# A change to a kernel

A Trainium2 kernel in Tile. Each change is traced through the code before it is run; then its result is given, and at the end why.

## The reference

~~~python
import jax, jax.numpy as jnp
from jax import lax
import numpy as np
D_MODEL = 1024
BATCH = 1
SEQ = 512
DEPTH = 1
CONV_WIDTH = D_MODEL
CONV_K = 3
RET_HEADS = 4
RET_QK_DIM = D_MODEL // RET_HEADS
RET_V_DIM = 2 * RET_QK_DIM
RET_QK = RET_HEADS * RET_QK_DIM
RET_V = RET_HEADS * RET_V_DIM
CHUNK = 128
ROPE_BASE = 10000.0
D_FF = -(-8 * D_MODEL // (3 * 256)) * 256
EPS = 1e-6
IN_SIZES = (CONV_WIDTH, CONV_WIDTH, CONV_WIDTH, RET_QK, RET_QK, RET_V, RET_V, D_MODEL, D_MODEL)
N_IN = sum(IN_SIZES)
kernel_name = "hybrid_shortconv_retention_gated_block"
def rmsnorm(x, g):
    xf = x.astype(jnp.float32)
    y = xf * lax.rsqrt(jnp.mean(xf * xf, axis=-1, keepdims=True) + EPS)
    return (y * g.astype(jnp.float32)).astype(x.dtype)
def rotary(t):
    s, d = t.shape[1], t.shape[-1]
    pos = jnp.arange(s, dtype=jnp.float32)
    freqs = ROPE_BASE ** (-jnp.arange(0, d, 2, dtype=jnp.float32) / d)
    ang = pos[:, None] * freqs[None, :]
    cos = jnp.cos(ang)[None, :, None, :]
    sin = jnp.sin(ang)[None, :, None, :]
    t1, t2 = t[..., : d // 2], t[..., d // 2:]
    return jnp.concatenate([t1 * cos - t2 * sin, t1 * sin + t2 * cos], axis=-1)
def retention_chunkwise(q, k, v, log_gamma, strict):
    b, h, s, dk = q.shape
    dv = v.shape[-1]
    n_chunks = s // CHUNK
    def chunks(t):
        return jnp.moveaxis(t.reshape(b, h, n_chunks, CHUNK, t.shape[-1]), 2, 0)
    idx = jnp.arange(CHUNK, dtype=jnp.float32)
    diff = idx[:, None] - idx[None, :]
    mask = (diff > 0) if strict else (diff >= 0)
    lg = log_gamma[:, None, None]
    intra_decay = jnp.where(mask[None], jnp.exp(jnp.maximum(diff, 0.0)[None] * lg), 0.0)
    xi = jnp.exp((idx + 1.0)[None, :] * log_gamma[:, None])[..., None]
    zeta = jnp.exp((CHUNK - 1.0 - idx)[None, :] * log_gamma[:, None])[..., None]
    chunk_decay = jnp.exp(CHUNK * log_gamma)[:, None, None]
    def step(state, qkv):
        qc, kc, vc = qkv
        scores = jnp.einsum('bhcd,bhmd->bhcm', qc, kc) * intra_decay
        inner = jnp.einsum('bhcm,bhme->bhce', scores, vc)
        cross = jnp.einsum('bhcd,bhde->bhce', qc, state) * xi
        state = chunk_decay * state + jnp.einsum('bhcd,bhce->bhde', kc * zeta, vc)
        return state, inner + cross
    state0 = jnp.zeros((b, h, dk, dv), jnp.float32)
    _, out = lax.scan(step, state0, (chunks(q), chunks(k), chunks(v)))
    return jnp.moveaxis(out, 0, 2).reshape(b, h, s, dv)
def setup_inputs(seed: int = 0) -> dict:
    key = jax.random.key(seed)
    ks = jax.random.split(key, 16)
    f32 = jnp.float32
    def normal(k, shape, scale):
        return jax.random.normal(k, shape, f32) * scale
    def gain(k, shape):
        return 1.0 + 0.05 * jax.random.normal(k, shape, f32)
    base_logit = jnp.log(2.0 ** (5.0 + jnp.arange(RET_HEADS, dtype=f32)) - 1.0)
    return {
        "x": jax.random.normal(ks[0], (BATCH, SEQ, D_MODEL), f32),
        "g_mix": gain(ks[1], (DEPTH, D_MODEL)),
        "w_in": normal(ks[2], (DEPTH, D_MODEL, N_IN), D_MODEL ** -0.5),
        "w_conv": normal(ks[3], (DEPTH, CONV_K, CONV_WIDTH), CONV_K ** -0.5),
        "dec_f": base_logit[None] + 0.01 * jax.random.normal(ks[4], (DEPTH, RET_HEADS), f32),
        "dec_b": base_logit[None] + 0.01 * jax.random.normal(ks[5], (DEPTH, RET_HEADS), f32),
        "g_ret": gain(ks[6], (DEPTH, RET_V)),
        "w_a_out": normal(ks[7], (DEPTH, CONV_WIDTH, D_MODEL), CONV_WIDTH ** -0.5),
        "w_r_out": normal(ks[8], (DEPTH, RET_V, D_MODEL), RET_V ** -0.5),
        "w_o": normal(ks[9], (DEPTH, D_MODEL, D_MODEL), D_MODEL ** -0.5),
        "g_ffn": gain(ks[10], (DEPTH, D_MODEL)),
        "w_ff_gate": normal(ks[11], (DEPTH, D_MODEL, D_FF), D_MODEL ** -0.5),
        "w_ff_up": normal(ks[12], (DEPTH, D_MODEL, D_FF), D_MODEL ** -0.5),
        "w_ff_down": normal(ks[13], (DEPTH, D_FF, D_MODEL), D_FF ** -0.5),
        "g_final": gain(ks[14], (D_MODEL,)),
    }
def reference(x, g_mix, w_in, w_conv, dec_f, dec_b, g_ret, w_a_out, w_r_out, w_o,
              g_ffn, w_ff_gate, w_ff_up, w_ff_down, g_final):
    b, s, _ = x.shape
    dt = x.dtype
    split_points = [int(p) for p in np.cumsum(IN_SIZES)[:-1]]
    for l in range(DEPTH):
        h = rmsnorm(x, g_mix[l])
        proj = h @ w_in[l]
        xc, gb, gc, q, k, v, g_sw, gate_a, gate_r = jnp.split(proj, split_points, axis=-1)
        u = gc * xc
        u_pad = jnp.pad(u, ((0, 0), (CONV_K // 2, CONV_K // 2), (0, 0)))
        conv = u_pad[:, 0:s] * w_conv[l, 0]
        for tap in range(1, CONV_K):
            conv = conv + u_pad[:, tap:tap + s] * w_conv[l, tap]
        y_a = (gb * conv) @ w_a_out[l]
        qf = rotary(q.reshape(b, s, RET_HEADS, RET_QK_DIM).astype(jnp.float32)) * (RET_QK_DIM ** -0.5)
        kf = rotary(k.reshape(b, s, RET_HEADS, RET_QK_DIM).astype(jnp.float32))
        vf = v.reshape(b, s, RET_HEADS, RET_V_DIM).astype(jnp.float32)
        qf, kf, vf = (jnp.transpose(t, (0, 2, 1, 3)) for t in (qf, kf, vf))
        lg_f = jax.nn.log_sigmoid(dec_f[l].astype(jnp.float32))
        lg_b = jax.nn.log_sigmoid(dec_b[l].astype(jnp.float32))
        ret_f = retention_chunkwise(qf, kf, vf, lg_f, strict=False)
        ret_b = jnp.flip(retention_chunkwise(jnp.flip(qf, 2), jnp.flip(kf, 2), jnp.flip(vf, 2),
                                             lg_b, strict=True), 2)
        ret = ret_f + ret_b
        mu = jnp.mean(ret, axis=-1, keepdims=True)
        var = jnp.mean(jnp.square(ret - mu), axis=-1, keepdims=True)
        ret = (ret - mu) * lax.rsqrt(var + EPS)
        ret = jnp.transpose(ret, (0, 2, 1, 3)).reshape(b, s, RET_V) * g_ret[l].astype(jnp.float32)
        y_r = (ret.astype(dt) * jax.nn.silu(g_sw)) @ w_r_out[l]
        merged = jax.nn.sigmoid(gate_a) * y_a + jax.nn.sigmoid(gate_r) * y_r
        x = x + merged @ w_o[l]
        h2 = rmsnorm(x, g_ffn[l])
        x = x + (jax.nn.silu(h2 @ w_ff_gate[l]) * (h2 @ w_ff_up[l])) @ w_ff_down[l]
    return rmsnorm(x, g_final)
_drawn_inputs = setup_inputs
def setup_inputs(seed=0):
    import zlib
    import numpy as np
    out = dict(_drawn_inputs(seed))
    spreads = {}
    factors = {'g_ret': 3.725}
    for name, (base, spread) in spreads.items():
        noise = np.random.default_rng([zlib.crc32(name.encode()), seed]).standard_normal(out[name].shape)
        drawn = base * np.exp(spread * noise) if base else spread * noise
        out[name] = __import__('jax').numpy.asarray(drawn.astype(out[name].dtype))
    for name, factor in factors.items():
        out[name] = (out[name] * factor).astype(out[name].dtype)
    return out
~~~

## The kernel

This version passes the check below.

~~~python
from contextlib import ExitStack
import numpy as np
import concourse.bacc as bacc
import concourse.bass as bass
import concourse.tile as tile
from concourse import mybir
from concourse._compat import with_exitstack
from concourse.bass_utils import run_bass_kernel_spmd
from concourse.masks import make_identity
F32 = mybir.dt.float32
F32R = mybir.dt.float32r
AF = mybir.ActivationFunctionType
ALU = mybir.AluOpType
P = 128
D = 1024
S = 512
KD = D // P
NB = S // P
HEADS = 4
QK = 256
VD = 512
FF = 2816
NFB = FF // P
EPS = 1e-6
C_XC, C_GB, C_GC, C_Q, C_K, C_V, C_G, C_GA, C_GR = (
    0, 1024, 2048, 3072, 4096, 5120, 7168, 9216, 10240)
O_GMIX, O_GFFN, O_GRET, O_CONV, O_DEC, N_COLS = 0, 8, 16, 32, 56, 64
FF_PARTS = ((0, 12), (12, 10))
CH = 2048
def plan():
    out = []
    def wide(name, c):
        out.append((name, c))
    def a(name, col):
        out.append((name, 0, 8, col, 256))
    def b(name, row, nk, col, nc):
        out.append((name, row, nk, col, nc))
    def v(h):
        for r in (0, 512):
            b("w_in", r, 4, C_V + h * VD, 512)
    def g(h):
        for r in (0, 512):
            b("w_in", r, 4, C_G + h * VD, 512)
    def qk(h):
        a("w_in", C_Q + h * QK)
        a("w_in", C_K + h * QK)
    def wr(h):
        for c in (0, 512):
            b("w_r_out", h * VD, 4, c, 512)
    def mix(s):
        for c in (C_XC, C_GC, C_GB):
            a("w_in", c + s * 256)
    v(0), qk(0), g(0)
    for h in range(HEADS - 1):
        qk(h + 1), v(h + 1), wr(h), g(h + 1)
    mix(0), mix(1), wr(3), mix(2), mix(3)
    for j in range(4):
        a("w_in", C_GR + j * 256)
    for j in range(4):
        a("w_in", C_GA + j * 256)
        a("w_a_out", j * 256)
    for j in range(4):
        a("w_o", j * 256)
    for k0, n in FF_PARTS:
        for j in range(n // 2):
            a("w_ff_gate", (k0 + 2 * j) * P)
            a("w_ff_up", (k0 + 2 * j) * P)
        if n == 12:
            for c in (0, 512):
                for k in range(0, n, 4):
                    b("w_ff_down", (k0 + k) * P, 4, c, 512)
        else:
            for k in range(0, n - 2, 4):
                for c in (0, 512):
                    b("w_ff_down", (k0 + k) * P, 4, c, 512)
            b("w_ff_down", (k0 + n - 2) * P, 2, 0, 1024)
    return out
PLAN = plan()
@with_exitstack
def block_kernel(ctx: ExitStack, tc: tile.TileContext, xT, wpack, cols, rot, g_final, out):
    nc = tc.nc
    const = ctx.enter_context(tc.tile_pool(name="const", bufs=1))
    big = ctx.enter_context(tc.tile_pool(name="big", bufs=14))
    stage = ctx.enter_context(tc.tile_pool(name="stage", bufs=2))
    wpool = ctx.enter_context(tc.tile_pool(name="wpool", bufs=5))
    tmp = ctx.enter_context(tc.tile_pool(name="tmp", bufs=6))
    upool = ctx.enter_context(tc.tile_pool(name="upool", bufs=2))
    small = ctx.enter_context(tc.tile_pool(name="small", bufs=4))
    psum = ctx.enter_context(tc.tile_pool(name="psum", bufs=8, space=bass.MemoryType.PSUM))
    def bigtile(dt=F32, n=4):
        return big.tile([P, n, 512], dt, tag="big", name="big", padded_shape=[P, 4, 512])
    def t512(dt=F32):
        return tmp.tile([P, 512], dt, tag="t512", name="t512")
    def bank():
        return psum.tile([P, 512], F32, tag="bank", name="bank")
    def split(src, hi, lo, scale=None):
        if scale is None:
            nc.scalar.copy(hi, src)
            nc.vector.tensor_tensor(out=lo, in0=src, in1=hi.bitcast(F32), op=ALU.subtract)
        else:
            nc.scalar.activation(hi, src, AF.Copy, scale=scale)
            nc.vector.scalar_tensor_tensor(
                out=lo, in0=src, scalar=scale, in1=hi.bitcast(F32),
                op0=ALU.mult, op1=ALU.subtract)
    pos = [0]
    ready = []
    def prefetch(pieces=1):
        i = pos[0]
        if i >= len(PLAN):
            return
        pos[0] += 1
        st = stage.tile([P, CH], F32, tag="stage", name="stage")
        n = CH // 2
        hs, ls = [], []
        step = CH // pieces
        for c in range(pieces):
            nc.sync.dma_start(st[:, c * step:(c + 1) * step], wpack[i][:, c * step:(c + 1) * step])
        for half in range(2):
            hi = wpool.tile([P, n], F32R, tag="whi", name="whi")
            lo = wpool.tile([P, n], F32R, tag="wlo", name="wlo")
            hs.append(hi)
            ls.append(lo)
            for c in range(max(1, pieces // 2)):
                m = n // max(1, pieces // 2)
                sl = slice(c * m, (c + 1) * m)
                split(st[:, half * n + c * m:half * n + (c + 1) * m], hi[:, sl], lo[:, sl])
        ready.append((hs, ls))
    class Chunk:
        def __init__(self):
            if not ready:
                prefetch()
            (self.hs, self.ls) = ready.pop(0)
            _, _, self.nk, _, self.nc = PLAN[pos[0] - len(ready) - 1]
            prefetch()
        def w(self, k, c0, n):
            per = self.nk // 2
            hi, lo = self.hs[k // per], self.ls[k // per]
            o = (k % per) * self.nc + c0
            return hi[:, o:o + n], lo[:, o:o + n]
    def mm3(ps, left, right, first, last):
        (lh, ll), (rh, rl) = left, right
        nc.tensor.matmul(ps, lh, rh, start=first, stop=False)
        nc.tensor.matmul(ps, lh, rl, start=False, stop=False)
        nc.tensor.matmul(ps, ll, rh, start=False, stop=last)
    def act_pair(tiles, k, sl=slice(0, S)):
        hi, lo = tiles
        return hi[k // 4][:, k % 4, sl], lo[k // 4][:, k % 4, sl]
    def feature_major(rhs, evict, block0=0):
        c = Chunk()
        for m in range(2):
            ps = bank()
            for k in range(8):
                mm3(ps, c.w(k, m * P, P), act_pair(rhs, k), k == 0, k == 7)
            evict(block0 + m, ps)
    def token_major(lhs, evict):
        pss = [bank() for _ in range(NB)]
        for half in range(2):
            c = Chunk()
            for k in range(4):
                kk = half * 4 + k
                for nb in range(NB):
                    mm3(pss[nb], act_pair(lhs, kk, slice(nb * P, (nb + 1) * P)),
                        c.w(k, 0, 512), kk == 0, kk == 7)
        for nb in range(NB):
            evict(nb, pss[nb])
    cols_sb = const.tile([P, N_COLS], F32, name="cols_sb")
    nc.scalar.dma_start(cols_sb, cols)
    gmix = cols_sb[:, O_GMIX:O_GMIX + 8]
    gffn = cols_sb[:, O_GFFN:O_GFFN + 8]
    gret = cols_sb[:, O_GRET:O_GRET + 16]
    wconv = cols_sb[:, O_CONV:O_CONV + 24]
    xg = ([bigtile(F32R), bigtile(F32R)], [bigtile(F32R), bigtile(F32R)])
    xs = [bigtile(), bigtile()]
    for k in range(0, 8, 2):
        nc.scalar.dma_start(xs[k // 4][:, k % 4:k % 4 + 2, :], xT[:, k:k + 2, :])
        if k == 0:
            prefetch(4)
    prefetch(2)
    ident = const.tile([P, P], F32, name="ident")
    make_identity(nc, ident)
    ones = const.tile([P, P], F32, name="ones")
    nc.vector.memset(ones, 1.0)
    ones_r = const.tile([P, 2], F32R, name="ones_r")
    nc.vector.tensor_copy(ones_r, ones[:, 0:2])
    mhalf = const.tile([P, 8], F32, name="mhalf")
    nc.gpsimd.memset(mhalf, -0.5)
    rcs = const.tile([P, 2, 512], F32, name="rcs")
    nc.scalar.dma_start(rcs, rot)
    class SumSq:
        def __init__(self):
            self.acc = None
        def add(self, src):
            sq = t512()
            nc.scalar.activation(sq, src, AF.Square)
            if self.acc is None:
                self.acc = upool.tile([P, 512], F32, tag="sumsq", name="sumsq", bufs=1)
                nc.vector.tensor_copy(self.acc, sq)
            else:
                nc.vector.tensor_tensor(out=self.acc, in0=self.acc, in1=sq, op=ALU.add)
        def split(self):
            self.hi, self.lo = t512(F32R), t512(F32R)
            split(self.acc, self.hi, self.lo)
        def rstd_tokens(self):
            ps = bank()
            for nb in range(NB):
                sl = slice(nb * P, (nb + 1) * P)
                nc.tensor.matmul(ps[:, 2 * nb:2 * nb + 2], self.hi[:, sl], ones_r, start=True, stop=False)
                nc.tensor.matmul(ps[:, 2 * nb:2 * nb + 2], self.lo[:, sl], ones_r, start=False, stop=True)
            r = small.tile([P, NB], F32, tag="rtok", name="rtok", bufs=2)
            v = small.tile([P, NB], F32, tag="rtokv", name="rtokv", bufs=2)
            nc.vector.tensor_scalar(
                out=v, in0=ps[:, 0:2 * NB].rearrange("p (n two) -> p n two", two=2)[:, :, 0],
                scalar1=1.0 / D, scalar2=EPS, op0=ALU.mult, op1=ALU.add)
            nc.gpsimd.tensor_tensor(out=r, in0=v, in1=mhalf[:, 0:NB], op=ALU.pow)
            self.diag = t512()
            for nb in range(NB):
                nc.vector.tensor_scalar_mul(self.diag[:, nb * P:(nb + 1) * P], ident, r[:, nb:nb + 1])
            return r
        def rstd_row(self):
            ps = bank()
            nc.tensor.matmul(ps, ones, self.diag, start=True, stop=True)
            return ps
    ss = SumSq()
    for k in range(8):
        src = xs[k // 4][:, k % 4, :]
        split(src, xg[0][k // 4][:, k % 4, :], xg[1][k // 4][:, k % 4, :], gmix[:, k:k + 1])
    for k in range(8):
        ss.add(xs[k // 4][:, k % 4, :])
    ss.split()
    dec = cols_sb[:, O_DEC:O_DEC + 8]
    lw = const.tile([P, 6, 8], F32, name="lw")
    nc.vector.tensor_scalar_mul(lw[:, 0], dec, -1.0)
    nc.vector.tensor_tensor(out=lw[:, 0], in0=lw[:, 0], in1=dec, op=ALU.min)
    nc.vector.memset(lw[:, 1], float(np.float32(np.e)))
    nc.gpsimd.tensor_tensor(out=lw[:, 2], in0=lw[:, 1], in1=lw[:, 0], op=ALU.pow)
    nc.vector.tensor_scalar_add(lw[:, 3], lw[:, 2], 2.0)
    nc.vector.reciprocal(lw[:, 3], lw[:, 3])
    nc.vector.tensor_tensor(out=lw[:, 2], in0=lw[:, 2], in1=lw[:, 3], op=ALU.mult)
    nc.vector.tensor_tensor(out=lw[:, 3], in0=lw[:, 2], in1=lw[:, 2], op=ALU.mult)
    nc.vector.tensor_scalar(out=lw[:, 4], in0=lw[:, 3], scalar1=1.0 / 19, scalar2=1.0 / 17,
                            op0=ALU.mult, op1=ALU.add)
    for j in range(15, 0, -2):
        nc.vector.tensor_tensor(out=lw[:, 4], in0=lw[:, 4], in1=lw[:, 3], op=ALU.mult)
        nc.vector.tensor_scalar_add(lw[:, 4], lw[:, 4], 1.0 / j)
    nc.vector.scalar_tensor_tensor(out=lw[:, 4], in0=lw[:, 2], scalar=2.0, in1=lw[:, 4],
                                   op0=ALU.mult, op1=ALU.mult)
    lgam = const.tile([P, 8], F32, name="lgam")
    nc.vector.tensor_scalar_min(lgam, dec, 0.0)
    nc.vector.tensor_tensor(out=lgam, in0=lgam, in1=lw[:, 4], op=ALU.subtract)
    nc.vector.tensor_scalar_mul(lgam[:, 4:8], lgam[:, 4:8], -1.0)
    delta_i = big.tile([P, 896], mybir.dt.int32, tag="big", name="delta_i", padded_shape=[P, 2048])
    nc.gpsimd.iota(delta_i, pattern=[[1, 896]], base=-384, channel_multiplier=-1)
    delta = const.tile([P, 896], F32, name="delta")
    nc.vector.tensor_copy(delta, delta_i)
    def decay(h):
        scr = big.tile([P, 896], F32, tag="big", name="scr", padded_shape=[P, 2048])
        tab = upool.tile([P, 896], F32, tag="decay", name="decay", bufs=1)
        nc.vector.tensor_scalar(out=scr, in0=delta, scalar1=0.0, scalar2=lgam[:, 4 + h:5 + h],
                                op0=ALU.min, op1=ALU.mult)
        nc.vector.tensor_scalar(out=tab, in0=delta, scalar1=0.0, scalar2=lgam[:, h:h + 1],
                                op0=ALU.max, op1=ALU.mult)
        nc.vector.tensor_tensor(out=scr, in0=scr, in1=tab, op=ALU.add)
        nc.scalar.activation(tab, scr, AF.Exp)
        return tab
    rtok = [None]
    def do_v():
        vv = (bigtile(F32R), bigtile(F32R))
        def ev(nb, ps):
            split(ps, vv[0][:, nb, :], vv[1][:, nb, :], rtok[0][:, nb:nb + 1])
        return vv, ev
    def do_g():
        sg = bigtile()
        def ev(nb, ps):
            s = t512()
            nc.scalar.activation(s, ps, AF.Sigmoid, scale=rtok[0][:, nb:nb + 1])
            nc.vector.scalar_tensor_tensor(out=sg[:, nb, :], in0=ps, scalar=rtok[0][:, nb:nb + 1],
                                           in1=s, op0=ALU.mult, op1=ALU.mult)
        return sg, ev
    def do_qk():
        t = (bigtile(F32R), bigtile(F32R))
        for j in range(2):
            pss = {}
            feature_major(xg, lambda m, ps: pss.__setitem__(m, ps))
            cos, sin = rcs[:, 0, :], rcs[:, 1, :]
            for i, (c1, c2, op) in enumerate(((cos, sin, ALU.subtract), (sin, cos, ALU.add))):
                a, b = t512(), t512()
                nc.vector.tensor_tensor(out=a, in0=pss[0], in1=c1, op=ALU.mult)
                nc.vector.tensor_tensor(out=b, in0=pss[1], in1=c2, op=ALU.mult)
                nc.vector.tensor_tensor(out=a, in0=a, in1=b, op=op)
                split(a, t[0][:, 2 * j + i, :], t[1][:, 2 * j + i, :])
        return t
    def do_scores(h, qk):
        tab = decay(h)
        p = (bigtile(F32R), bigtile(F32R))
        for mb in range(NB):
            ps = bank()
            for d in range(2):
                sl = slice(mb * P, (mb + 1) * P)
                mm3(ps, (qk[0][:, 2 + d, sl], qk[1][:, 2 + d, sl]), (qk[0][:, d, :], qk[1][:, d, :]),
                    d == 0, d == 1)
            t = t512()
            o = (3 - mb) * P
            nc.vector.scalar_tensor_tensor(out=t, in0=ps, scalar=QK ** -0.5, in1=tab[:, o:o + 512],
                                           op0=ALU.mult, op1=ALU.mult)
            split(t, p[0][:, mb, :], p[1][:, mb, :])
        return p
    def do_pv(p, vv, sg):
        t = bigtile()
        for nb in range(NB):
            ps = bank()
            sl = slice(nb * P, (nb + 1) * P)
            for mb in range(NB):
                mm3(ps, (p[0][:, mb, sl], p[1][:, mb, sl]), (vv[0][:, mb, :], vv[1][:, mb, :]),
                    mb == 0, mb == NB - 1)
            st = small.tile([P, 6], F32, tag="bnst", name="bnst")
            mv = small.tile([P, 4], F32, tag="bnmv", name="bnmv")
            nc.vector.bn_stats(st, ps)
            nc.vector.bn_aggr(mv[:, 0:2], st)
            nc.vector.tensor_scalar_add(mv[:, 2:3], mv[:, 1:2], EPS)
            nc.gpsimd.tensor_tensor(out=mv[:, 3:4], in0=mv[:, 2:3], in1=mhalf[:, 0:1], op=ALU.pow)
            nc.vector.tensor_scalar(out=t[:, nb, :], in0=ps, scalar1=mv[:, 0:1], scalar2=mv[:, 3:4],
                                    op0=ALU.subtract, op1=ALU.mult)
            nc.vector.tensor_tensor(out=t[:, nb, :], in0=t[:, nb, :], in1=sg[:, nb, :], op=ALU.mult)
        return t
    def do_t(h, t):
        yr = (bigtile(F32R), bigtile(F32R))
        for eb in range(4):
            ps = bank()
            for nb in range(NB):
                nc.tensor.transpose(ps[:, nb * P:(nb + 1) * P], t[:, nb, eb * P:(eb + 1) * P], ident)
            g = gret[:, 4 * h + eb:4 * h + eb + 1]
            split(ps, yr[0][:, eb, :], yr[1][:, eb, :], g)
        return yr
    yacc = [bigtile(), bigtile()]
    def do_wr(h, yr):
        for half in range(2):
            c = Chunk()
            for m in range(4):
                ps = bank()
                for k in range(4):
                    mm3(ps, c.w(k, m * P, P), (yr[0][:, k, :], yr[1][:, k, :]), k == 0, k == 3)
                dst = yacc[half][:, m, :]
                if h == 0:
                    nc.scalar.copy(dst, ps)
                else:
                    nc.vector.tensor_tensor(out=dst, in0=ps, in1=dst, op=ALU.add)
    z = ([None, None], [None, None])
    r2b = const.tile([P, 512], F32, name="r2b")
    rrow = const.tile([P, 512], F32, name="rrow")
    def do_mix(s, between=None):
        if s % 2 == 0:
            for i in range(2):
                z[i][s // 2] = bigtile(F32R)
        us = []
        def ev_x(m, ps):
            a = t512()
            nc.vector.tensor_tensor(out=a, in0=ps, in1=r2b, op=ALU.mult)
            us.append(a)
        feature_major(xg, ev_x)
        if between:
            between()
        cv = []
        def ev_c(m, ps):
            b = 2 * s + m
            u = upool.tile([P, 514], F32, tag="u", name="u")
            nc.vector.memset(u[:, 0:1], 0.0)
            nc.vector.memset(u[:, 513:514], 0.0)
            nc.vector.tensor_tensor(out=u[:, 1:513], in0=ps, in1=us[m], op=ALU.mult)
            c = t512()
            nc.scalar.activation(c, u[:, 0:512], AF.Copy, scale=wconv[:, 3 * b:3 * b + 1])
            for tap in (1, 2):
                nc.vector.scalar_tensor_tensor(
                    out=c, in0=u[:, tap:tap + 512], scalar=wconv[:, 3 * b + tap:3 * b + tap + 1],
                    in1=c, op0=ALU.mult, op1=ALU.add)
            nc.vector.tensor_tensor(out=c, in0=c, in1=rrow, op=ALU.mult)
            cv.append(c)
        feature_major(xg, ev_c)
        def ev_b(m, ps):
            b = 2 * s + m
            c = cv[m]
            nc.vector.tensor_tensor(out=c, in0=ps, in1=c, op=ALU.mult)
            split(c, z[0][b // 4][:, b % 4, :], z[1][b // 4][:, b % 4, :])
        feature_major(xg, ev_b)
    vv, ev = do_v()
    pend = []
    token_major(xg, lambda nb, ps: pend.append((nb, ps)))
    rtok[0] = ss.rstd_tokens()
    for nb, ps in pend:
        ev(nb, ps)
    ps = ss.rstd_row()
    nc.scalar.copy(rrow, ps)
    nc.vector.tensor_tensor(out=r2b, in0=rrow, in1=rrow, op=ALU.mult)
    nc.vector.tensor_tensor(out=rcs[:, 0, :], in0=rcs[:, 0, :], in1=rrow, op=ALU.mult)
    nc.vector.tensor_tensor(out=rcs[:, 1, :], in0=rcs[:, 1, :], in1=rrow, op=ALU.mult)
    qk = do_qk()
    sg, ev = do_g()
    token_major(xg, ev)
    for h in range(HEADS):
        p = do_scores(h, qk)
        if h < HEADS - 1:
            qk = do_qk()
            t = do_pv(p, vv, sg)
            vv, ev = do_v()
            token_major(xg, ev)
            yr = do_t(h, t)
            do_wr(h, yr)
            sg, ev = do_g()
            token_major(xg, ev)
        else:
            do_mix(0)
            t = do_pv(p, vv, sg)
            box = []
            do_mix(1, lambda: box.append(do_t(h, t)))
            do_wr(h, box[0])
            do_mix(2)
            do_mix(3)
    def ev_gr(b, ps):
        a = t512()
        nc.vector.tensor_tensor(out=a, in0=ps, in1=rrow, op=ALU.mult)
        nc.scalar.activation(a, a, AF.Sigmoid)
        y = yacc[b // 4][:, b % 4, :]
        nc.vector.tensor_tensor(out=y, in0=y, in1=a, op=ALU.mult)
    for j in range(4):
        feature_major(xg, ev_gr, 2 * j)
    mt = ([bigtile(F32R), bigtile(F32R)], [bigtile(F32R), bigtile(F32R)])
    for j in range(4):
        sa = []
        def ev_ga(b, ps):
            a = t512()
            nc.vector.tensor_tensor(out=a, in0=ps, in1=rrow, op=ALU.mult)
            nc.scalar.activation(a, a, AF.Sigmoid)
            sa.append(a)
        feature_major(xg, ev_ga, 2 * j)
        def ev_ya(b, ps):
            a = sa[b % 2]
            nc.vector.tensor_tensor(out=a, in0=ps, in1=a, op=ALU.mult)
            nc.vector.tensor_tensor(out=a, in0=a, in1=yacc[b // 4][:, b % 4, :], op=ALU.add)
            split(a, mt[0][b // 4][:, b % 4, :], mt[1][b // 4][:, b % 4, :])
        feature_major(z, ev_ya, 2 * j)
    xs = [bigtile(), bigtile()]
    for k in range(2):
        nc.sync.dma_start(xs[k], xT[:, 4 * k:4 * k + 4, :])
    x1g = ([bigtile(F32R), bigtile(F32R)], [bigtile(F32R), bigtile(F32R)])
    ss = SumSq()
    def ev_o(b, ps):
        x1 = xs[b // 4][:, b % 4, :]
        nc.vector.tensor_tensor(out=x1, in0=ps, in1=x1, op=ALU.add)
        split(x1, x1g[0][b // 4][:, b % 4, :], x1g[1][b // 4][:, b % 4, :], gffn[:, b:b + 1])
        ss.add(x1)
    for j in range(4):
        feature_major(mt, ev_o, 2 * j)
    ss.split()
    act = [None] * 6
    def ev_gate(b, ps, box):
        a, s = t512(), t512()
        nc.vector.tensor_tensor(out=a, in0=ps, in1=rrow, op=ALU.mult)
        nc.scalar.activation(s, a, AF.Sigmoid)
        nc.vector.tensor_tensor(out=a, in0=a, in1=s, op=ALU.mult)
        nc.vector.tensor_tensor(out=a, in0=a, in1=rrow, op=ALU.mult)
        box.append(a)
    def ev_up(b, ps, box):
        a = box[b % 2]
        nc.vector.tensor_tensor(out=a, in0=ps, in1=a, op=ALU.mult)
        split(a, act[b // 4][:, b % 4, :], act[3 + b // 4][:, b % 4, :])
    def pair(j):
        if j % 2 == 0:
            act[j // 2], act[3 + j // 2] = bigtile(F32R), bigtile(F32R)
        box = []
        feature_major(x1g, lambda b, ps: ev_gate(b, ps, box), 2 * j)
        feature_major(x1g, lambda b, ps: ev_up(b, ps, box), 2 * j)
    def pair_first():
        act[0], act[3] = bigtile(F32R), bigtile(F32R)
        gp, box = [], []
        feature_major(x1g, lambda b, ps: gp.append((b, ps)), 0)
        ss.rstd_tokens()
        up = []
        feature_major(x1g, lambda b, ps: up.append((b, ps)), 0)
        nc.scalar.copy(rrow, ss.rstd_row())
        for b, ps in gp:
            ev_gate(b, ps, box)
        for b, ps in up:
            ev_up(b, ps, box)
    y = [bigtile(), bigtile()]
    def residual():
        for half in range(2):
            for nb in range(NB):
                ps = bank()
                for j in range(4):
                    nc.tensor.transpose(ps[:, j * P:(j + 1) * P], xs[half][:, j, nb * P:(nb + 1) * P], ident)
                nc.scalar.copy(y[half][:, nb, :], ps)
    def down_mm(c, k, half_col, nb, ps, kk, n):
        hi, lo = act[kk // 4], act[3 + kk // 4]
        sl = slice(nb * P, (nb + 1) * P)
        mm3(ps, (hi[:, kk % 4, sl], lo[:, kk % 4, sl]), c.w(k, half_col, 512), kk == 0, kk == n - 1)
    pair_first()
    pair(1)
    residual()
    for j in range(2, 6):
        pair(j)
    for half in range(2):
        pss = [bank() for _ in range(NB)]
        for kc in range(3):
            c = Chunk()
            for k in range(4):
                for nb in range(NB):
                    down_mm(c, k, 0, nb, pss[nb], 4 * kc + k, 12)
        for nb in range(NB):
            nc.vector.tensor_tensor(out=y[half][:, nb, :], in0=pss[nb], in1=y[half][:, nb, :], op=ALU.add)
    for j in range(5):
        pair(j)
    gf = const.tile([P, D], F32, name="gf")
    nc.sync.dma_start(gf, g_final)
    pss = [[bank() for _ in range(NB)] for _ in range(2)]
    for kc in range(2):
        for half in range(2):
            c = Chunk()
            for k in range(4):
                for nb in range(NB):
                    down_mm(c, k, 0, nb, pss[half][nb], 4 * kc + k, 10)
    c = Chunk()
    for nb in range(NB):
        ac = small.tile([P, 6], F32, tag="fin", name="fin")
        for half in range(2):
            for k in range(2):
                down_mm(c, k, half * 512, nb, pss[half][nb], 8 + k, 10)
            yt = y[half][:, nb, :]
            nc.vector.tensor_tensor(out=yt, in0=pss[half][nb], in1=yt, op=ALU.add)
            sq = t512()
            nc.scalar.activation(sq, yt, AF.Square, accum_out=ac[:, half:half + 1])
        nc.vector.tensor_tensor(out=ac[:, 2:3], in0=ac[:, 0:1], in1=ac[:, 1:2], op=ALU.add)
        nc.vector.tensor_scalar(out=ac[:, 3:4], in0=ac[:, 2:3], scalar1=1.0 / D, scalar2=EPS,
                                op0=ALU.mult, op1=ALU.add)
        nc.gpsimd.tensor_tensor(out=ac[:, 4:5], in0=ac[:, 3:4], in1=mhalf[:, 0:1], op=ALU.pow)
        for half in range(2):
            yt = y[half][:, nb, :]
            sl = slice(half * 512, (half + 1) * 512)
            nc.vector.scalar_tensor_tensor(out=yt, in0=yt, scalar=ac[:, 4:5], in1=gf[:, sl],
                                           op0=ALU.mult, op1=ALU.mult)
            nc.sync.dma_start(out[nb * P:(nb + 1) * P, sl], yt)
def pack_weights(arrays):
    out = np.empty((len(PLAN), P, CH), np.float32)
    for i, (name, row, nk, col, ncol) in enumerate(PLAN):
        blk = arrays[name][row:row + nk * P, col:col + ncol]
        out[i] = blk.reshape(nk, P, ncol).transpose(1, 0, 2).reshape(P, CH)
    return out
def rotation():
    pos = np.arange(S, dtype=np.float32)
    e = -np.arange(0, QK, 2, dtype=np.float32) / np.float32(QK)
    freqs = np.power(np.float64(10000.0), e.astype(np.float64)).astype(np.float32)
    ang = (freqs[:, None] * pos[None, :]).astype(np.float64)
    return np.stack([np.cos(ang), np.sin(ang)], axis=1).astype(np.float32)
def by_partition(v, n):
    return v.reshape(n, P).T
def kernel(**inputs):
    a = {k: np.asarray(v) for k, v in inputs.items()}
    w = {k: a[k][0] for k in ("w_in", "w_a_out", "w_r_out", "w_o", "w_ff_gate", "w_ff_up", "w_ff_down")}
    cols = np.concatenate([
        by_partition(a["g_mix"][0], 8), by_partition(a["g_ffn"][0], 8), by_partition(a["g_ret"][0], 16),
        a["w_conv"][0].reshape(3, 8, P).transpose(2, 1, 0).reshape(P, 24),
        np.broadcast_to(np.concatenate([a["dec_f"][0], a["dec_b"][0]])[None], (P, 8)),
    ], axis=1)
    arrays = {
        "xT": np.ascontiguousarray(a["x"][0].T.reshape(KD, P, S).transpose(1, 0, 2)),
        "wpack": pack_weights(w),
        "cols": np.ascontiguousarray(cols),
        "rot": rotation(),
        "g_final": np.ascontiguousarray(np.broadcast_to(a["g_final"][None], (P, D))),
    }
    nc = bacc.Bacc("TRN2", target_bir_lowering=False, num_devices=1)
    args = [nc.dram_tensor(n, v.shape, F32, kind="ExternalInput").ap() for n, v in arrays.items()]
    args.append(nc.dram_tensor("y", (S, D), F32, kind="ExternalOutput").ap())
    with tile.TileContext(nc) as tc:
        block_kernel(tc, *args)
    r = run_bass_kernel_spmd(nc, [arrays], core_ids=[0])
    return r.results[0]["y"].reshape(1, S, D)
~~~

## The check

Each version is built for the chip and then run in the instruction-level simulator with its race detector on. The run must end, and the outputs must be finite and agree with the reference within bounds. A version can fail by a data race, a semaphore race, a deadlock, NaN or inf, wrong values, a read of memory that it has not written, or a refusal by the build. The simulator fills memory that was never written with NaN and refuses most reads of bytes that still belong to an earlier tile. Tile gives a tile its slot at its first write; tiles of one tag take their slots in the order in which the code first writes them, while other ready work may be reordered; a deadlock over slots is found when the kernel is built.

## Change 1, to the kernel above

~~~diff
--- before.py
+++ after.py
@@ -24,9 +24,10 @@
 EPS = 1e-6
 C_XC, C_GB, C_GC, C_Q, C_K, C_V, C_G, C_GA, C_GR = (
     0, 1024, 2048, 3072, 4096, 5120, 7168, 9216, 10240)
-O_GMIX, O_GFFN, O_GRET, O_CONV, O_DEC, N_COLS = 0, 8, 16, 32, 56, 64
+O_GMIX, O_GFFN, O_GRET, O_CONV, N_COLS = 0, 8, 16, 32, 56
 FF_PARTS = ((0, 12), (12, 10))
 CH = 2048
+WARM = 8
 def plan():
     out = []
     def wide(name, c):
@@ -70,14 +71,15 @@
                 for k in range(0, n, 4):
                     b("w_ff_down", (k0 + k) * P, 4, c, 512)
         else:
-            for k in range(0, n - 2, 4):
-                for c in (0, 512):
-                    b("w_ff_down", (k0 + k) * P, 4, c, 512)
-            b("w_ff_down", (k0 + n - 2) * P, 2, 0, 1024)
+            for c in (0, 512):
+                b("w_ff_down", k0 * P, 4, c, 512)
+            b("w_ff_down", (k0 + 4) * P, 2, 0, 1024)
+            for c in (0, 512):
+                b("w_ff_down", (k0 + 6) * P, 4, c, 512)
     return out
 PLAN = plan()
 @with_exitstack
-def block_kernel(ctx: ExitStack, tc: tile.TileContext, xT, wpack, cols, rot, g_final, out):
+def block_kernel(ctx: ExitStack, tc: tile.TileContext, xT, wpack, cols, decs, rot, g_final, out):
     nc = tc.nc
     const = ctx.enter_context(tc.tile_pool(name="const", bufs=1))
     big = ctx.enter_context(tc.tile_pool(name="big", bufs=14))
@@ -104,7 +106,7 @@
                 op0=ALU.mult, op1=ALU.subtract)
     pos = [0]
     ready = []
-    def prefetch(pieces=1):
+    def prefetch(pieces=1, loads=None, splits=None):
         i = pos[0]
         if i >= len(PLAN):
             return
@@ -115,6 +117,8 @@
         step = CH // pieces
         for c in range(pieces):
             nc.sync.dma_start(st[:, c * step:(c + 1) * step], wpack[i][:, c * step:(c + 1) * step])
+            if loads:
+                loads(c)
         for half in range(2):
             hi = wpool.tile([P, n], F32R, tag="whi", name="whi")
             lo = wpool.tile([P, n], F32R, tag="wlo", name="wlo")
@@ -124,6 +128,8 @@
                 m = n // max(1, pieces // 2)
                 sl = slice(c * m, (c + 1) * m)
                 split(st[:, half * n + c * m:half * n + (c + 1) * m], hi[:, sl], lo[:, sl])
+                if splits:
+                    splits(half * max(1, pieces // 2) + c)
         ready.append((hs, ls))
     class Chunk:
         def __init__(self):
@@ -152,40 +158,52 @@
             for k in range(8):
                 mm3(ps, c.w(k, m * P, P), act_pair(rhs, k), k == 0, k == 7)
             evict(block0 + m, ps)
-    def token_major(lhs, evict):
+    def token_major(lhs, evict, before=None):
         pss = [bank() for _ in range(NB)]
         for half in range(2):
             c = Chunk()
             for k in range(4):
                 kk = half * 4 + k
+                if before:
+                    before(kk)
                 for nb in range(NB):
                     mm3(pss[nb], act_pair(lhs, kk, slice(nb * P, (nb + 1) * P)),
                         c.w(k, 0, 512), kk == 0, kk == 7)
         for nb in range(NB):
             evict(nb, pss[nb])
+    ones = const.tile([P, P], F32, name="ones")
+    nc.vector.memset(ones, 1.0)
+    ones_r = const.tile([P, 2], F32R, name="ones_r")
+    nc.scalar.copy(ones_r, ones[:, 0:2])
+    warm = bank()
+    for _ in range(WARM):
+        nc.tensor.matmul(warm[:, 0:P], ones, ones, start=True, stop=True)
     cols_sb = const.tile([P, N_COLS], F32, name="cols_sb")
-    nc.scalar.dma_start(cols_sb, cols)
     gmix = cols_sb[:, O_GMIX:O_GMIX + 8]
     gffn = cols_sb[:, O_GFFN:O_GFFN + 8]
     gret = cols_sb[:, O_GRET:O_GRET + 16]
     wconv = cols_sb[:, O_CONV:O_CONV + 24]
     xg = ([bigtile(F32R), bigtile(F32R)], [bigtile(F32R), bigtile(F32R)])
     xs = [bigtile(), bigtile()]
-    for k in range(0, 8, 2):
-        nc.scalar.dma_start(xs[k // 4][:, k % 4:k % 4 + 2, :], xT[:, k:k + 2, :])
+    def load_x(k, n=1):
         if k == 0:
-            prefetch(4)
+            nc.sync.dma_start(cols_sb, cols)
+        nc.sync.dma_start(xs[k // 4][:, k % 4:k % 4 + n, :], xT[:, k:k + n, :])
+    def split_x(k):
+        split(xs[k // 4][:, k % 4, :], xg[0][k // 4][:, k % 4, :], xg[1][k // 4][:, k % 4, :],
+              gmix[:, k:k + 1])
+    prefetch(4, load_x, split_x)
+    for k in (4, 6):
+        load_x(k, 2)
+    for k in range(4, 8):
+        split_x(k)
+    rcs = const.tile([P, 2, 512], F32, name="rcs")
     prefetch(2)
+    nc.sync.dma_start(rcs, rot)
     ident = const.tile([P, P], F32, name="ident")
     make_identity(nc, ident)
-    ones = const.tile([P, P], F32, name="ones")
-    nc.vector.memset(ones, 1.0)
-    ones_r = const.tile([P, 2], F32R, name="ones_r")
-    nc.vector.tensor_copy(ones_r, ones[:, 0:2])
     mhalf = const.tile([P, 8], F32, name="mhalf")
     nc.gpsimd.memset(mhalf, -0.5)
-    rcs = const.tile([P, 2, 512], F32, name="rcs")
-    nc.scalar.dma_start(rcs, rot)
     class SumSq:
         def __init__(self):
             self.acc = None
@@ -222,12 +240,10 @@
             return ps
     ss = SumSq()
     for k in range(8):
-        src = xs[k // 4][:, k % 4, :]
-        split(src, xg[0][k // 4][:, k % 4, :], xg[1][k // 4][:, k % 4, :], gmix[:, k:k + 1])
-    for k in range(8):
         ss.add(xs[k // 4][:, k % 4, :])
     ss.split()
-    dec = cols_sb[:, O_DEC:O_DEC + 8]
+    dec = upool.tile([P, 8], F32, tag="sumsq", name="dec", bufs=1, padded_shape=[P, 512])
+    nc.sync.dma_start(dec, decs)
     lw = const.tile([P, 6, 8], F32, name="lw")
     nc.vector.tensor_scalar_mul(lw[:, 0], dec, -1.0)
     nc.vector.tensor_tensor(out=lw[:, 0], in0=lw[:, 0], in1=dec, op=ALU.min)
@@ -254,7 +270,7 @@
     nc.vector.tensor_copy(delta, delta_i)
     def decay(h):
         scr = big.tile([P, 896], F32, tag="big", name="scr", padded_shape=[P, 2048])
-        tab = upool.tile([P, 896], F32, tag="decay", name="decay", bufs=1)
+        tab = upool.tile([P, 896], F32, tag="decay", name="decay", bufs=1, padded_shape=[P, D])
         nc.vector.tensor_scalar(out=scr, in0=delta, scalar1=0.0, scalar2=lgam[:, 4 + h:5 + h],
                                 op0=ALU.min, op1=ALU.mult)
         nc.vector.tensor_scalar(out=tab, in0=delta, scalar1=0.0, scalar2=lgam[:, h:h + 1],
@@ -276,11 +292,13 @@
             nc.vector.scalar_tensor_tensor(out=sg[:, nb, :], in0=ps, scalar=rtok[0][:, nb:nb + 1],
                                            in1=s, op0=ALU.mult, op1=ALU.mult)
         return sg, ev
-    def do_qk():
+    def do_qk(between=None):
         t = (bigtile(F32R), bigtile(F32R))
         for j in range(2):
             pss = {}
             feature_major(xg, lambda m, ps: pss.__setitem__(m, ps))
+            if between and j == 0:
+                between()
             cos, sin = rcs[:, 0, :], rcs[:, 1, :]
             for i, (c1, c2, op) in enumerate(((cos, sin, ALU.subtract), (sin, cos, ALU.add))):
                 a, b = t512(), t512()
@@ -382,17 +400,16 @@
             split(c, z[0][b // 4][:, b % 4, :], z[1][b // 4][:, b % 4, :])
         feature_major(xg, ev_b)
     vv, ev = do_v()
-    pend = []
-    token_major(xg, lambda nb, ps: pend.append((nb, ps)))
-    rtok[0] = ss.rstd_tokens()
-    for nb, ps in pend:
-        ev(nb, ps)
-    ps = ss.rstd_row()
-    nc.scalar.copy(rrow, ps)
-    nc.vector.tensor_tensor(out=r2b, in0=rrow, in1=rrow, op=ALU.mult)
-    nc.vector.tensor_tensor(out=rcs[:, 0, :], in0=rcs[:, 0, :], in1=rrow, op=ALU.mult)
-    nc.vector.tensor_tensor(out=rcs[:, 1, :], in0=rcs[:, 1, :], in1=rrow, op=ALU.mult)
-    qk = do_qk()
+    def before_v(kk):
+        if kk == 7:
+            rtok[0] = ss.rstd_tokens()
+    token_major(xg, ev, before_v)
+    def row_x():
+        nc.scalar.copy(rrow, ss.rstd_row())
+        for i in range(2):
+            nc.vector.tensor_tensor(out=rcs[:, i, :], in0=rcs[:, i, :], in1=rrow, op=ALU.mult)
+        nc.vector.tensor_tensor(out=r2b, in0=rrow, in1=rrow, op=ALU.mult)
+    qk = do_qk(row_x)
     sg, ev = do_g()
     token_major(xg, ev)
     for h in range(HEADS):
@@ -489,9 +506,11 @@
                     nc.tensor.transpose(ps[:, j * P:(j + 1) * P], xs[half][:, j, nb * P:(nb + 1) * P], ident)
                 nc.scalar.copy(y[half][:, nb, :], ps)
     def down_mm(c, k, half_col, nb, ps, kk, n):
+        down_part(c, k, half_col, 512, nb, ps, kk, n)
+    def down_part(c, k, c0, cn, nb, ps, kk, n):
         hi, lo = act[kk // 4], act[3 + kk // 4]
         sl = slice(nb * P, (nb + 1) * P)
-        mm3(ps, (hi[:, kk % 4, sl], lo[:, kk % 4, sl]), c.w(k, half_col, 512), kk == 0, kk == n - 1)
+        mm3(ps, (hi[:, kk % 4, sl], lo[:, kk % 4, sl]), c.w(k, c0, cn), kk == 0, kk == n - 1)
     pair_first()
     pair(1)
     residual()
@@ -508,35 +527,52 @@
             nc.vector.tensor_tensor(out=y[half][:, nb, :], in0=pss[nb], in1=y[half][:, nb, :], op=ALU.add)
     for j in range(5):
         pair(j)
-    gf = const.tile([P, D], F32, name="gf")
+    gf = upool.tile([P, D], F32, tag="decay", name="gf", bufs=1)
     nc.sync.dma_start(gf, g_final)
     pss = [[bank() for _ in range(NB)] for _ in range(2)]
-    for kc in range(2):
+    for half in range(2):
+        c = Chunk()
+        for k in range(4):
+            for nb in range(NB):
+                down_mm(c, k, 0, nb, pss[half][nb], k, 10)
+    c = Chunk()
+    for k in range(2):
         for half in range(2):
-            c = Chunk()
-            for k in range(4):
-                for nb in range(NB):
-                    down_mm(c, k, 0, nb, pss[half][nb], 4 * kc + k, 10)
-    c = Chunk()
+            for nb in range(NB):
+                down_mm(c, k, half * 512, nb, pss[half][nb], 4 + k, 6 if half and nb == NB - 1 else 10)
+    yt = y[1][:, NB - 1, :]
+    nc.vector.tensor_tensor(out=yt, in0=pss[1][NB - 1], in1=yt, op=ALU.add)
+    cs = [Chunk(), Chunk()]
     for nb in range(NB):
         ac = small.tile([P, 6], F32, tag="fin", name="fin")
-        for half in range(2):
-            for k in range(2):
-                down_mm(c, k, half * 512, nb, pss[half][nb], 8 + k, 10)
-            yt = y[half][:, nb, :]
-            nc.vector.tensor_tensor(out=yt, in0=pss[half][nb], in1=yt, op=ALU.add)
+        cuts = (0, 512, 1024) if nb < NB - 1 else (0, 512, 768, 1024)
+        for i, (c0, c1) in enumerate(zip(cuts, cuts[1:])):
+            half, o = c0 // 512, c0 % 512
+            n = c1 - c0
+            fresh = half == 1 and nb == NB - 1
+            ps = bank()[:, 0:n] if fresh else pss[half][nb]
+            for k in range(4):
+                down_part(cs[half], k, o, n, nb, ps, k if fresh else 6 + k, 4 if fresh else 10)
+            yt = y[half][:, nb, o:o + n]
+            nc.vector.tensor_tensor(out=yt, in0=ps, in1=yt, op=ALU.add)
             sq = t512()
-            nc.scalar.activation(sq, yt, AF.Square, accum_out=ac[:, half:half + 1])
-        nc.vector.tensor_tensor(out=ac[:, 2:3], in0=ac[:, 0:1], in1=ac[:, 1:2], op=ALU.add)
-        nc.vector.tensor_scalar(out=ac[:, 3:4], in0=ac[:, 2:3], scalar1=1.0 / D, scalar2=EPS,
-                                op0=ALU.mult, op1=ALU.add)
-        nc.gpsimd.tensor_tensor(out=ac[:, 4:5], in0=ac[:, 3:4], in1=mhalf[:, 0:1], op=ALU.pow)
-        for half in range(2):
-            yt = y[half][:, nb, :]
-            sl = slice(half * 512, (half + 1) * 512)
-            nc.vector.scalar_tensor_tensor(out=yt, in0=yt, scalar=ac[:, 4:5], in1=gf[:, sl],
-                                           op0=ALU.mult, op1=ALU.mult)
-            nc.sync.dma_start(out[nb * P:(nb + 1) * P, sl], yt)
+            nc.scalar.activation(sq[:, 0:n], yt, AF.Square, accum_out=ac[:, i:i + 1])
+            if i < len(cuts) - 2:
+                if i == 0:
+                    nc.vector.tensor_scalar(out=ac[:, 3:4], in0=ac[:, 0:1], scalar1=1.0 / D, scalar2=EPS,
+                                            op0=ALU.mult, op1=ALU.add)
+                else:
+                    nc.vector.scalar_tensor_tensor(out=ac[:, 3:4], in0=ac[:, i:i + 1], scalar=1.0 / D,
+                                                   in1=ac[:, 3:4], op0=ALU.mult, op1=ALU.add)
+            nc.vector.tensor_tensor(out=yt, in0=yt, in1=gf[:, c0:c1], op=ALU.mult)
+        i = len(cuts) - 2
+        nc.vector.scalar_tensor_tensor(out=ac[:, 4:5], in0=ac[:, i:i + 1], scalar=1.0 / D,
+                                       in1=ac[:, 3:4], op0=ALU.mult, op1=ALU.add)
+        nc.gpsimd.tensor_tensor(out=ac[:, 5:6], in0=ac[:, 4:5], in1=mhalf[:, 0:1], op=ALU.pow)
+        nc.scalar.activation(y[0][:, nb, :], y[0][:, nb, :], AF.Copy, scale=ac[:, 5:6])
+        nc.vector.tensor_scalar_mul(y[1][:, nb, :], y[1][:, nb, :], ac[:, 5:6])
+        for half in (1, 0):
+            nc.sync.dma_start(out[nb * P:(nb + 1) * P, half * 512:(half + 1) * 512], y[half][:, nb, :])
 def pack_weights(arrays):
     out = np.empty((len(PLAN), P, CH), np.float32)
     for i, (name, row, nk, col, ncol) in enumerate(PLAN):
@@ -557,12 +593,13 @@
     cols = np.concatenate([
         by_partition(a["g_mix"][0], 8), by_partition(a["g_ffn"][0], 8), by_partition(a["g_ret"][0], 16),
         a["w_conv"][0].reshape(3, 8, P).transpose(2, 1, 0).reshape(P, 24),
-        np.broadcast_to(np.concatenate([a["dec_f"][0], a["dec_b"][0]])[None], (P, 8)),
     ], axis=1)
+    decs = np.broadcast_to(np.concatenate([a["dec_f"][0], a["dec_b"][0]])[None], (P, 8))
     arrays = {
         "xT": np.ascontiguousarray(a["x"][0].T.reshape(KD, P, S).transpose(1, 0, 2)),
         "wpack": pack_weights(w),
         "cols": np.ascontiguousarray(cols),
+        "decs": np.ascontiguousarray(decs),
         "rot": rotation(),
         "g_final": np.ascontiguousarray(np.broadcast_to(a["g_final"][None], (P, D))),
     }
~~~

### Trace

1. The diff in order.
- `O_DEC` goes, `N_COLS` is 56, `WARM = 8` is new.
- `plan()`: the last `w_ff_down` part becomes rows k0..k0+3 (two pieces), a two-row piece at k0+4, then rows k0+6..k0+9 (two pieces).
- `block_kernel` gains `decs`. `prefetch` gains `loads` and `splits`; `token_major` gains `before`.
- `ones`, `ones_r` and eight warm matmuls move to the front (one tag "bank" slot).
- The x loads move to the sync queue, interleaved with piece 0; `split_x` replaces the split loop.
- `dec` goes into tag "sumsq"; `tab` is padded to `[P, D]`; `gf` goes into tag "decay".
- `do_qk` gains `between`; `rstd_tokens` and `rstd_row` move.
- `down_part` is new, and the final projection is rewritten with `cs`, `cuts` and `fresh`.
- The host packs `decs` separately.

2. Does the plan match its consumers? For k0=12 the final order is (rows 12–15, col 0), (rows 12–15, col 512), (rows 16–17, 1024 columns), (rows 18–21, col 0), (rows 18–21, col 512). The consumer takes two chunks in `for half`, one chunk with `half * 512`, then `cs = [Chunk(), Chunk()]`. The order matches. The two-row piece has `per = 1`, offset `half_col` up to 512, width 512, within the 1024-element tile.

3. Does `PLAN[pos[0] - len(ready) - 1]` still name the popped piece? Let N be the plan length. At the two-row chunk, pos is N-1 and one piece stays ready: index N-3. Its prefetch brings pos to N. The first of `cs` leaves one ready: index N-2; the second leaves none: N-1. Correct.

4. Can holding both `cs` chunks exhaust the five "whi" slots? Pieces N-3, N-2 and N-1 need six tiles. The sixth waits for the first half of N-3, whose readers are the k=0 matmuls of the two-row chunk. Those write banks already owned and need only splits that precede the sixth. The two `cs` chunks then hold four slots. No cycle.

5. Start-up: `loads(c)` runs with c=0..3, so `load_x` writes `xs[0][:, c]`, with `cols_sb` loaded at c=0. `splits(half * 2 + c)` gives 0, 1, 2, 3, each after its load. Loads of 4 and 6 with n=2 fill `xs[1]`, then `split_x(4..7)` follow. Every `xs` block and `gmix` has a writer before its reader, under Tile's dependencies.

6. Warm matmuls: fp32 operands from `ones`, written by `nc.vector.memset(ones, 1.0)`, output 128 columns of one bank. None of it is read, and TensorE may write PSUM. The later banks need at most four for `pss` and one for `rstd_tokens`. This closes.

7. `dec` in tag "sumsq", one slot: `acc` is first written in `ss.add`, last read in `ss.split()`; then `nc.sync.dma_start(dec, decs)` first writes `dec`. The next owner is the second SumSq much later, after `lgam` is made. For its slot the sync DMA waits only on work that depends on x, all issued before it. Columns 0–3 are `dec_f` and 4–7 `dec_b`, as before.

8. `gf` in tag "decay": the four `tab` tiles are read in `do_scores`, the last at h=3, before `nc.sync.dma_start(gf, g_final)`. The slot grows by 512 bytes while const loses 4096 for `gf`, so space falls.

9. `before_v` sets `rtok[0]` at kk=7, before `evict` uses it. Its reduction has its own bank, so its `start=True` clears nothing in the open V groups (the Trainium skill's PSUM page makes that clearing a per-bank effect). `self.diag` holds one "t512" slot until `row_x`. `row_x` runs at j=0 before the rotations and scales `rcs` once; `r2b` is made before any `do_mix`. Closed.

10. The final accumulation groups. For ordinary tiles kk runs 0–3, then 4–5 (`4 + k`), then 6–9 (`6 + k`), with stop at 9. For `pss[1][3]` the count is 6, so it stops at kk=5; its sum is added to `y[1][:, 3, :]` right away. That evicts the bank and leaves blocks 6–9 still to be added. By nb=3 the six banks of nb=0..2 and `pss[1][3]` are free, so both fresh banks can be had.

11. Which activations meet which weights in the fresh case? The call is `down_part(cs[half], k, o, n, nb, ps, k if fresh else 6 + k, 4 if fresh else 10)`. Inside, kk has two uses: the start and stop flags, and the operand: `hi, lo = act[kk // 4], act[3 + kk // 4]` with `hi[:, kk % 4, sl]`.
 For nb=0, half=1, k=0: kk=6, so `act[1][:, 2]` against weight row block 12+6. Right.
 For nb=3, half=1, fresh, k=0: kk=0, so `act[0][:, 0]` against `cs[1].w(0, 0, 256)`, which holds row block 18. The matching activation is `act[1][:, 2]`.
 For k=1, 2, 3 the operands are `act[0][:, 1..3]` instead of `act[1][:, 3]`, `act[2][:, 0]`, `act[2][:, 1]`.
 Does any remapping make up for it? `act` is only assigned in `pair` and `pair_first`; `pair(0)` refilled `act[0]` with blocks 12–15 of the hidden dimension. Nothing rebinds it before this call. So in tokens 384–511, columns 512–1023, blocks 12–15 of the activations are multiplied by weight rows of blocks 18–21, in both 256-column pieces, on every schedule.

12. Is the error large enough? Four of 22 hidden blocks are replaced by an unrelated product. The down-projection weights have scale `D_FF ** -0.5` and the hidden values are of order a few tenths, so the wrong share is roughly 0.2 per element against a residual stream somewhat above 1. The result is finite but off by around a tenth in those columns, and the row sum of squares also moves the first 512 columns of these tokens. A kernel that splits the operands of its projections into hi and lo parts has errors far below that.

13. The remaining lines. `ac` columns: sums in 0–2, running mean in 3, total in 4, power in 5; for nb=3 the i=1 step adds into column 3 and the last step takes i=2. Each is written before it is read. Squares are taken before `yt` is multiplied by `gf`. GpSimd touches only SBUF (`ac`, `mhalf`). The fresh outputs are 256 columns, inside one bank, with start at kk=0 and stop at kk=3. In-place scaling and the two output DMAs follow by tracked dependencies. No race or unwritten read appears.

14. Weighing: slots, banks, queue order and operands all close, so the build and run should reach the end. The certain fault is the shared use of `kk` in step 11: the fresh groups start correctly but read activation blocks 0–3 in place of 6–9. The forecast is finite, wrong values in the last token block.

Verdict before the run: it gives wrong values (chance of passing: 3 in 100).

### Result

The version gave wrong values.

~~~text
output 0 (1, 512, 1024): relative error 7.219e-02 (under 2e-2 is asked for); farthest at (0, 470, 606): 0.11831068992614746 for -0.8565549850463867
~~~

## Trying a fix

Step 11 found it: the farthest element, token 470 and column 606, lies in tokens 384–511 and the fresh piece 512–767, where `kk` 0–3 picks the wrong activation blocks. The repair has to keep `kk` at `6 + k` for the operand while start and stop still fall on k=0 and k=3.

~~~diff
--- before.py
+++ after.py
@@ -508,8 +508,8 @@
     def down_mm(c, k, half_col, nb, ps, kk, n):
         down_part(c, k, half_col, 512, nb, ps, kk, n)
-    def down_part(c, k, c0, cn, nb, ps, kk, n):
+    def down_part(c, k, c0, cn, nb, ps, kk, n, first=0):
         hi, lo = act[kk // 4], act[3 + kk // 4]
         sl = slice(nb * P, (nb + 1) * P)
-        mm3(ps, (hi[:, kk % 4, sl], lo[:, kk % 4, sl]), c.w(k, c0, cn), kk == 0, kk == n - 1)
+        mm3(ps, (hi[:, kk % 4, sl], lo[:, kk % 4, sl]), c.w(k, c0, cn), kk == first, kk == n - 1)
     pair_first()
     pair(1)
@@ -553,5 +553,5 @@
             ps = bank()[:, 0:n] if fresh else pss[half][nb]
             for k in range(4):
-                down_part(cs[half], k, o, n, nb, ps, k if fresh else 6 + k, 4 if fresh else 10)
+                down_part(cs[half], k, o, n, nb, ps, 6 + k, 10, 6 if fresh else 0)
             yt = y[half][:, nb, o:o + n]
             nc.vector.tensor_tensor(out=yt, in0=ps, in1=yt, op=ALU.add)
~~~

The fresh groups now read activation blocks 6–9 against weight blocks 18–21, start at `kk == 6` and stop at 9. Every other call keeps `first=0`, so its flags are unchanged, and `pss[1][3]` still stops at 5. No tile, bank or transfer is added. What remains is a second numerical fault hidden under the first; the plan order, the partial sum and the mean over three pieces all recount correctly. Chance of passing: 96 in 100.

The patched version passed the check.

The pass confirms that the patched version ends and that its values lie within bounds; it was not run on a chip. The patch cures the fault: `6 + k` now names the activation block, and `kk == first` sets the start flag at whatever block the group begins. It gives up nothing of the change, since `cuts`, the fresh banks and both held chunks stay. It adds no order, and no other printed call needs mending.

## Why change 1 failed

The rule comes from the code: both operands of a contraction must name the same block, whatever index opens or closes the accumulation group. Before the change every group of the down-projection began at block 0, so `kk == 0` could serve as the start flag while the same `kk` selected the activations. The fresh groups are the first to begin at a later block. A chip would multiply the same wrong operands, so the code settles that it is harmed.

The trace in hindsight. Step 11 decided it. Step 12 guessed the size from operand scales; the message settles it at 7.219e-02 against 2e-2. Step 4's conclusion, that both `cs` chunks can be held at once, is borne out for the build and the simulator: the failing run ended, and the patched version keeps `cs = [Chunk(), Chunk()]` and passes. Step 11 is wrong in one detail that changes nothing: `pair(0)` binds the new `act[0]` but writes only blocks 12 and 13 of the hidden dimension, and `pair(1)` writes blocks 14 and 15. Step 6 counts only the banks asked for soon after the warm one; the last projection holds eight, and the warm bank is free by then. No run showed a second fault.

To carry over. When a change moves the block at which an accumulation group begins or ends, check two things apart: that both operands of each matmul name the same block, and that start and stop fall on the group's first and last matmul. One index may serve both, as `kk` does in the patch, if the flags compare it with the group's own bounds.
